# A change to a kernel

A Trainium2 kernel in raw Bass. Each change is traced through the code before it is run; then its result is given, and at the end why.

## The inputs

From the reference program:

~~~python
D_MODEL = 1024
BATCH = 1
SEQ = 256
DEPTH = 2
HEAD_DIM = 64
ROPE_THETA = 10000.0
EPS = 1e-6
Q_BLOCK = 128
A_HEADS = 4
MOBA_BLOCK = 256
MOBA_TOPK = 3
B_HEADS = 8
B_KV_HEADS = 2
WINDOW = 128
C_HEADS = 4
C_HALF = HEAD_DIM // 2
N_BRANCH = 3
D_FF = 2816
CONV_W = 3
A_W = A_HEADS * HEAD_DIM
B_QW = B_HEADS * HEAD_DIM
B_KVW = B_KV_HEADS * HEAD_DIM
C_W = C_HEADS * HEAD_DIM
IN_SIZES = (A_W, A_W, A_W, B_QW, B_KVW, B_KVW, C_W, C_W, C_W, N_BRANCH * D_MODEL)
IN_COLS = sum(IN_SIZES)
SPLIT_POINTS = tuple(np.cumsum(IN_SIZES)[:-1].tolist())
RWKV_HEADS = 8
RWKV_HEAD_DIM = 64
RWKV_WIDTH = RWKV_HEADS * RWKV_HEAD_DIM
DECAY_LORA = 64
AAA_LORA = 64
GATE_LORA = 128
RWKV_GN_EPS = 64e-5
RWKV_COLS = 3 * RWKV_WIDTH + DECAY_LORA + AAA_LORA + GATE_LORA
CONF_WIDTH = 256
CONF_CONV_WIDTH = 31
CONF_COLS = 2 * CONF_WIDTH
SHORT_WIDTH = 256
SHORT_CONV_WIDTH = 3
SHORT_COLS = 3 * SHORT_WIDTH
N_BRANCHES = 3
GATE_COLS = N_BRANCHES * D_MODEL
N_EXPERTS = 8
TOP_K = 2
def setup_inputs(seed=0):
    out = dict(first_inputs(seed))
    for name, value in second_inputs(seed + 1).items():
        if name != "x":
            out[name + "_2"] = value
    return out
def setup_inputs(seed=0):
    import zlib
    import numpy as np
    out = dict(_drawn_inputs(seed))
    spreads = {}
    factors = {'qn_a': 7.883,
     'kn_a': 8.0,
     'qn_b': 8.0,
     'kn_b': 8.0,
     'sinks': 7.046,
     'qn_c': 3.396,
     'kn_c': 3.256,
     'subln': 3.274,
     'conv_b': 4.725,
     'rwkv_w2_2': 8.0,
     'rwkv_a0_2': 5.546,
     'rwkv_k_k_2': 43.535,
     'rwkv_k_a_2': 7.489,
     'rwkv_ln_g_2': 30.483,
     'rwkv_ln_b_2': 29.517,
     'conf_dw_b_2': 5.206,
     'conf_ln_g_2': 21.696,
     'conf_ln_b_2': 23.408}
    for name, (base, spread) in spreads.items():
        noise = np.random.default_rng([zlib.crc32(name.encode()), seed]).standard_normal(out[name].shape)
        drawn = base * np.exp(spread * noise) if base else spread * noise
        out[name] = __import__('jax').numpy.asarray(drawn.astype(out[name].dtype))
    for name, factor in factors.items():
        out[name] = (out[name] * factor).astype(out[name].dtype)
    return out
~~~

## The kernel

This version passes the check below. Parts that the changes do not touch are left out, as marked.

~~~python
from contextlib import ExitStack
import numpy as np
import concourse.bass as bass
from concourse import mybir
F32 = mybir.dt.float32
F32R = mybir.dt.float32r
ALU = mybir.AluOpType
ACT = mybir.ActivationFunctionType
AX = mybir.AxisListType
P = 128
SEQ = 256
TB = SEQ // P
D = 1024
KT = D // P
DEPTH = 2
FF = 2816
FJ = FF // 256
# ... lines 18 to 20 left out
HD = 64
# ... lines 22 to 30 left out
N_IN1 = 21
N_PROJ = 4
N_OUT = 4
# ... lines 34 to 38 left out
FFN_0 = MIX2_0 + MIX2
# ... lines 40 to 47 left out
def ffn_order():
    order = []
    for j in range(FJ):
        order += [("gate", j), ("up", j)]
        if j:
            order.append(("down", j - 1))
    return order + [("down", FJ - 1)]
def moe_order():
    order = []
# ... lines 57 to 63 left out
FFN_UNIT = {key: n for n, key in enumerate(ffn_order())}
class Rotation:
    def __init__(self, early, late, turnover):
        self.at = [i % early if i < turnover else (i - turnover) % late for i in range(FFN)]
# ... lines 68 to 90 left out
        self.at, self.size = {}, 0
    def add(self, name, width):
        self.at[name] = (self.size, width)
# ... lines 94 to 117 left out
        self.now, self.steps, self.kind, self.start = 0, {}, "once", 0
    def done(self, *key):
        key = self._named(key)
        self.now += 1
        self.steps[key] = (self.kind, self.now - self.start)
        return self.sem, 1
    def _value(self, kind, n, lag=0):
# ... lines 125 to 132 left out
    def of(self, *key):
        last = self._named(key)
        key = last if last in self.steps or last in self.known else key
        return self.sem, self._value(*(self.steps.get(key) or self.known.get(key, ("once", 1))))
# ... lines 137 to 143 left out
        self.kind, self.start = "turn", self.now
# ... lines 145 to 149 left out
        self.kind, self.start = "after", self.now
        self.where["turn"], self.where["last"] = self.where["turns"], True
def emit(nc, known, stream, par_d, cst_d, rows_d, x_d, out_d, n_stages):
# ... lines 153 to 155 left out
    with ctx:
# ... lines 157 to 168 left out
        xT = sb("xT", KT * SEQ)
        xT_at = nc.sbuf_base - 4 * KT * SEQ
        gates = sb("gates", 24 * SEQ)
        gates_at = nc.sbuf_base - 4 * 24 * SEQ
        yT = sb("yT", KT * SEQ)
        yT_at = nc.sbuf_base - 4 * KT * SEQ
        small = sb("small", 512)
        mh = sb("minus_half", 1)
        Z = sb("Z", 21504)
        z_at = nc.sbuf_base - 4 * 21504
# ... lines 179 to 186 stand in the diff
        in_hi = rounded("in_hi", 17408, 2 * UNIT)
        ring_lo = rounded("ring_lo", 0, RING * UNIT, ring_at)
        x1_hi, x1_lo = (rounded(n, a, KT * SEQ, base).rearrange("p (k n) -> p k n", k=KT)
                        for n, a, base in (("x1_hi", 0, xT_at), ("x1_lo", 10368, None)))
        mix_hi = rounded("mix_hi", 6144, SPLIT * UNIT)
        first_hi = rounded("first_hi", 0, UNIT)
        gates_lo = rounded("gates_lo", 0, 24 * SEQ, gates_at).rearrange("p (k n) -> p k n", k=24)
        sum_hi = x1_hi
        aside_lo = rounded("aside_lo", 13312, 2 * UNIT)
        out_hi = [rounded(f"out_hi{n}", at, UNIT, base) for n, (at, base) in
                  enumerate(((19456, None), (17408, None), (4096, None), (0, yT_at)))]
# ... lines 198 to 201 left out
        banks = [ctx.enter_context(nc.psum_tensor(f"bank{i}", [P, 512], F32))[:, :] for i in range(8)]
# ... lines 203 to 217 left out
        T = steps("matmul_done")
        A = steps("scalar_done")
        V = steps("vector_done")
# ... lines 221 to 252 left out
            return s_moe_slot[b], e * (16 * MOE_SLOT.uses[b]) + 16 * MOE_SLOT.nth(i)
        def moe_part(w, i):
            b = MOE_PART.at[i]
            if b < SPLIT:
                return w[:, b * UNIT:(b + 1) * UNIT]
# ... lines 258 to 265 stand in the diff
        QK_PAIRS = [(0, 2), (2, 2), (4, 2), (6, 2), (8, 1), (9, 2), (11, 2)]
        JOBS = []
        for h in range(4):
            JOBS.append(("a", h, h // 2, 64 * (h % 2), h // 2, 2 + h // 2, 64 * (h % 2), 64, h * 64))
        for h in range(8):
# ... lines 271 to 279 left out
        PAIR_OF = {c + j: i for i, (c, m) in enumerate(QK_PAIRS) for j in range(m)}
# ... lines 281 to 292 left out
        def norm_cols(i):
            c, m = QK_PAIRS[i]
            return slice(norm_at(c), norm_at(c) + m * TB * tile_heads(c))
        def attention_schedule():
            out, step_at = [], [2 * k for k in STEP_IN]
            def step(half):
# ... lines 299 to 441 left out
        def _(sp):
# ... lines 443 to 459 left out
            for u in range(n_main):
                if HOME[u] in HOME[:u]:
                    user = max(w for w in range(u) if HOME[w] == HOME[u])
                    split = any(f <= user < f + FFN for f in ffn_starts)
                    sp.wait_ge(*(V.of("lo", user) if split else T.of("unit", user)))
# ... lines 465 to 523 left out
        def _(pe):
            where["last"] = False
            mm = nc.tensor.matmul
# ... lines 527 to 537 left out
            def first_unit(src, tag, l, ready, cleared, u, w, x, ahead, weights=None):
                def product(tb, ks):
                    return tokens_split(banks[3], w, x, (tb,), ready=lambda k: V.of("x_lo", tag, l, tb, k), ks=ks,
# ... lines 541 to 547 left out
                turn_block(src, tag, l, 1, ready[1], lambda k: V.of("x_lo", tag, l, 0, k | 1))
                if not ahead and not weights:
                    pe.wait_ge(*V.of("lo", u))
                product(0, range(ahead, KT))
                product(1, range(KT)).then_inc(*T.done("unit", u))
# ... lines 553 to 559 left out
            def features(bank, w, c, ks):
                wv = w.rearrange("p (k n) -> p k n", k=KT)
                for k in ks:
                    r = mm(bank[:, c * SEQ:(c + 1) * SEQ], wv[:, k, c * P:(c + 1) * P], xk[:, k, :],
                           start=(k == 0), stop=(k == KT - 1))
                return r
            def features_split(bank, w, x, halves=(0, 1)):
                for c in halves:
                    for k in range(KT):
                        at = slice(k * 256 + c * P, k * 256 + (c + 1) * P)
                        for a, b in ((0, 0), (0, 1), (1, 0)):
# ... lines 571 to 576 stand in the diff
                    for k in ks:
                        if weights:
                            pe.wait_ge(*weights(k))
                        if ready:
                            pe.wait_ge(*ready(k))
                        for a, b in ((0, 0), (0, 1), (1, 0)):
                            r = mm(bank[:, tb * SEQ:(tb + 1) * SEQ], x[b][:, k, tb * P:(tb + 1) * P],
                                   w[a][:, k * 256:(k + 1) * 256], start=(k == 0 and a == b), stop=(k == KT - 1 and a == 1))
                return r
            def ffn_parts(n):
                return (part(w_hi, n), part(w_lo, n)), (x_hi, x_lo)
            def rows_split(j, n, key):
                last = j == FJ - 1
                order = [(c, tb, half) for c in range(2) for tb in range(TB) for half in range(2)]
                if last:
                    order = [(c, tb, half) for tb in range(TB) for half in range(2) for c in range(2)]
                for c, tb, half in order:
                    for a, b in ((h_hi, w_hi), (h_lo, w_hi), (h_hi, w_lo)):
                        r = mm(banks[2 * tb + half], a[:, j % 2, c, tb * P:(tb + 1) * P],
# ... lines 596 to 601 left out
            def project(l, blk, splits, u0, last_ready, bank_free=None, last_turned=None):
# ... lines 603 to 606 left out
                for n, (c, b) in enumerate(BRANCHES[blk]):
                    bank = banks[4 + n % 4]
# ... lines 609 to 629 left out
            def project_out(l, blk, u0):
# ... lines 631 to 633 left out
                for n, c, tb, half in steps:
# ... lines 635 to 643 left out
                    if (c, tb, half) == (1, 1, 1):
                        r.then_inc(*T.done("unit", u))
# ... lines 646 to 648 left out
            def block1(l):
# ... lines 650 to 655 left out
                def half(n, c):
# ... lines 657 to 665 left out
                    if c:
                        r.then_inc(*T.done("unit", u))
                    if (n, c) == (1, 1):
                        turn_first("b1", l)
                for kind, n in SCHED:
# ... lines 671 to 700 left out
                    elif kind == "score":
# ... lines 702 to 710 left out
                        for late in range(2):
                            for bank, (br, h, ot, ob, qt, kt, base, kk_, vc) in zip(score_banks(n), PAIRS[n]):
                                q = qk[base:base + kk_, qt * SEQ:(qt + 1) * SEQ]
                                k = qk[base:base + kk_, kt * SEQ:(kt + 1) * SEQ]
                                if late:
                                    mm(bank[:, 128:384], q[:, 128:256], k, start=True, stop=True).then_inc(*T.done("score", l, n))
# ... lines 717 to 728 left out
                    elif kind == "value" and values_in(n):
# ... lines 730 to 732 left out
                        for late in range(2):
                            for j in range(2):
                                br, h, ot, ob, qt, kt, base, kk_, vc = PAIRS[n][j] if br_pairs(n) else PAIRS[n - 1 + j][1]
                                dst, turned = banks[3][ob:ob + HD, 0:SEQ], probTs[turned_to(n)][:, j * 384:(j + 1) * 384]
                                if late:
                                    mm(dst[:, 128:256], vtm[:, 1, vc:vc + HD], turned[:, 256:384], start=False, stop=True)\
                                        .then_inc(*T.done("value", l, n))
                                else:
                                    mm(dst, vtm[:, 0, vc:vc + HD], turned[:, 0:256], start=True, stop=False)
                for i in range(2):
# ... lines 743 to 745 left out
                    r = mm(banks[0][:, i * SEQ:(i + 1) * SEQ], ct("ones64"), cs[:, i * SEQ:(i + 1) * SEQ],
                           start=True, stop=True)
                r.then_inc(*T.done("csum", l))
                pe.wait_ge(*A.of("in1", l, N_IN1 - 1))
                pe.wait_ge(*A.of("y", l, 5))
                project(l, "b1", (2, 4, 2), u0 + N_IN1, lambda: pe.wait_ge(*V.of("cnormed", l)))
                project_out(l, "b1", u0 + N_IN1 + N_PROJ)
                f0 = u0 + N_IN1 + N_PROJ + N_OUT
                first_unit(wides["f1"], "f1", l, [V.of("normed", "f1", l, tb) for tb in range(TB)], V.of("x_out", "b1", l, 1),
                           f0, *ffn_parts(0), 6)
                for (kind, j), n in FFN_UNIT.items():
                    u = f0 + n
                    if n == 0:
                        continue
                    pe.wait_ge(*V.of("lo", u))
                    if kind == "down":
# ... lines 762 to 770 stand in the diff
                        turn_first("f1", l)
                        T.same(("gate", l, 0), ("first", "f1", l))
                T.same(("rows", "f1", l, 1, 1), ("unit", u))
            def swiglu():
                first_unit(xr, "f2", 0, [V.of("x1", 0, tb) for tb in range(TB)], V.of("lnres", "ln1", 0, 1), FFN_0, *ffn_parts(0), KT)
                for (kind, j), n in FFN_UNIT.items():
                    u = FFN_0 + n
                    if n == 0:
                        continue
                    pe.wait_ge(*V.of("lo", u))
                    if kind == "down":
# ... lines 782 to 790 stand in the diff
                        turn_first("f2", 0)
                        T.same(("dense_gate", 0), ("first", "f2", 0))
                T.same(("rows", "f2", 0, 1, 1), ("unit", u))
            def rwkv(l, fill, conformer):
                tc = nc.tensor
                def heads_and_chunks(hs):
                    return [(h, slice(64 * c, 64 * c + 64)) for h in hs for c in range(2)]
                fill(START_FILL[0])
                pe.wait_ge(*A.of("tanh", l))
                for x in range(2):
                    for t in range(4):
                        r = mm(banks[2 * x + t // 2][:, (t % 2) * SEQ:(t % 2 + 1) * SEQ],
# ... lines 803 to 808 left out
                for i in range(2):
                    mm(banks[i], ct("ones64"), flat(t3)[:, i * 512:(i + 1) * 512], start=True, stop=True)\
# ... lines 811 to 836 left out
                for p in range(TB):
# ... lines 838 to 894 left out
                    for cc in range(2):
# ... lines 896 to 904 left out
                        for t in range(4):
                            dst = banks[0][ch, t * P:(t + 1) * P]
# ... lines 907 to 920 left out
                        for t in range(4):
                            dst, two = banks[3][:, t * P:(t + 1) * P], slice(t * P, (t + 1) * P)
# ... lines 923 to 925 left out
                        for t in range(4):
                            dst = banks[2][ch, t * P:(t + 1) * P]
# ... lines 928 to 939 left out
            def mixer(l, u0):
# ... lines 941 to 946 left out
                def quarter(n, q):
# ... lines 948 to 952 left out
                    if q == 3:
                        r.then_inc(*T.done("unit", u))
                for n in range(1, 7):
# ... lines 956 to 961 left out
                    features_split(banks[4 + n % 4], (part(mix_hi, n), slot_lo(u0 + n)), (x_hi, x_lo))\
                        .then_inc(*T.done("unit", u0 + n))
# ... lines 964 to 966 left out
                def conformer(step):
                    bank = banks[4 + fill.next_unit() % 4]
# ... lines 969 to 977 left out
                    r.then_inc(*T.done(("confmean", "confvar")[step], l))
# ... lines 979 to 1008 left out
            if n_stages == 4:
# ... lines 1010 to 1015 left out
                mm(three[:, 2, :], ct("ones"), sel[:, 1, 0:8], start=False, stop=True).then_inc(*T.done("places"))
# ... lines 1017 to 1028 left out
                def turn(n, peeled, last=False):
                    where["turn"] = n
                    def up(kind, j):
# ... lines 1032 to 1051 left out
                    def down(j):
# ... lines 1053 to 1057 left out
                        order = [(c, half) for c in range(2) for half in range(2)]
                        if last and j == FJ - 1:
                            order = [(c, half) for half in range(2) for c in range(2)]
# ... lines 1061 to 1118 left out
        def _(sc):
            where["last"] = False
            act_ = nc.scalar.activation
            def xT_out(tag, l, gain):
                for k in (0, 1, 4, 5):
                    sc.wait_ge(*T.of("turned", tag, l, 1, k | 1))
                    src = turn_bank(k)[:, (k % 2) * SEQ:(k % 2 + 1) * SEQ]
                    act_(xk[:, k, :], src, ACT.Copy, scale=pr(gain, k) if gain else 1.0)\
                        .then_inc(*A.done("xT", tag, l))
            def x_block_out(tb, k):
                sc.wait_ge(*T.of("turned", "f2", 1, tb, k | 1))
                at = slice(tb * P, (tb + 1) * P)
                src = turn_bank(k).rearrange("p (c n) -> p c n", c=2)[:, :, at]
                act_(xk[:, k:k + 2, at], src, ACT.Copy).then_inc(*A.done("x_block", tb, k))
            def x_hi_out(tag, l, tb, gain, dst=x_hi, ks=range(KT)):
                for k in ks:
                    at = slice(tb * P, (tb + 1) * P)
# ... lines 1136 to 1138 left out
                    if gain:
                        act_(dst[:, k, at], src[:, k % 2, :], ACT.Copy, scale=pr(gain, k)).then_inc(*A.done("x_hi", tag, l, tb, k))
                    elif k % 2:
                        act_(dst[:, k - 1:k + 1, at], src, ACT.Copy).then_inc(*A.done("x_hi", tag, l, tb, k))
            def tokens_out(tag, l, u):
                sc.wait_ge(*T.of("unit", u))
                act_(first_tokens, banks[3], ACT.Copy).then_inc(*A.done("first_tokens", tag, l))
            def out_split(o0, n, free):
# ... lines 1147 to 1149 left out
                act_(out_hi[n], slot(o0 + n), ACT.Copy).then_inc(*A.done("hi", o0 + n))
            def sum_split(blk, l, n):
                sc.wait_ge(*V.of("merged", blk, l, 8 + n))
                at = 8 * BRANCHES[blk][0][1] + 2 * n
                act_(sum_hi[:, 2 * n:2 * n + 2, :], gk[:, at:at + 2, :], ACT.Copy).then_inc(*A.done("sum_hi", blk, l, n))
            def ffn_split(f0, n):
                sc.wait_ge(*loaded(f0 + n))
                if n >= SPLIT:
# ... lines 1158 to 1172 stand in the diff
                act_(junk[:, at], xr[:, tb, at], ACT.Square, accum_out=sm(f"ss{tag}", 4)[:, 2 * tb + half:2 * tb + half + 1])\
                    .then_inc(*A.done("ss", tag, l, tb, half))
                if half:
                    sc.wait_ge(*A.last())
            def block1(l):
                u0 = l * LAYER1
                def split(n):
                    if n < N_IN1:
                        sc.wait_ge(*loaded(u0 + n))
                        if n >= 3:
                            sc.wait_ge(*T.of("unit", u0 + n - 2))
                        act_(in_half(n) if n else first_hi, slot(u0 + n), ACT.Copy).then_inc(*A.done("hi", u0 + n))
                if l:
                    sc.wait_ge(*T.of("unit", u0 - SPLIT))
                    split(0)
                    sc.wait_ge(*T.of("unit", u0 - 2))
# ... lines 1189 to 1193 left out
                    x_hi_out("b1", l, 0, f"attn_norm{l}", x1_hi, range(2, KT))
                    x_hi_out("b1", l, 1, f"attn_norm{l}", x1_hi)
                else:
# ... lines 1197 to 1202 left out
                    for q in range(4):
                        at = slice(q * 512, (q + 1) * 512)
                        act_(first_hi[:, at], slot(u0)[:, at], ACT.Copy).then_inc(*A.done("hi", u0, q))
                    x_hi_out("b1", l, 1, f"attn_norm{l}", x1_hi)
                    split(1)
                def unit(n):
                    u = u0 + n
                    bank = banks[4 + n % 2] if n else banks[2]
                    sc.wait_ge(*(T.of("unit", u) if n else T.of("first", "b1", l)))
# ... lines 1212 to 1217 left out
                    elif n == 5:
                        act_(qk[:, 8 * SEQ:9 * SEQ], bank[:, 0:SEQ], ACT.Copy, scale=pr(f"q_gain{l}", 8)).then_inc(*A.done("q8", l))
                        act_(squares[:, 8 * SEQ:9 * SEQ], bank[:, 0:SEQ], ACT.Square).then_inc(*A.done("square", l, 8))
                        act_(vb_rows, bank[:, SEQ:2 * SEQ], ACT.Copy).then_inc(*A.done("in1", l, n))
                    elif n < 9:
                        c = QK_TILES[2 * n]
                        act_(squares[:, c * SEQ:(c + 2) * SEQ], bank, ACT.Square).then_inc(*A.done("square", l, c + 1))
# ... lines 1225 to 1230 left out
                for kind, n in SCHED:
# ... lines 1232 to 1271 left out
                    elif kind == "turn":
# ... lines 1273 to 1276 left out
                        if br_pairs(n):
                            act_(to[:, 0:512], banks[2], ACT.Copy).then_inc(*A.done("probT", l, n))
                            for j in range(2):
                                act_(to[:, (4 + j) * P:(5 + j) * P], turned_late(n, j), ACT.Copy)\
                                    .then_inc(*A.done("probT", l, n))
                        else:
                            act_(to[:, (n % 2) * 384:(n % 2 + 1) * 384], banks[2][:, 0:384], ACT.Copy).then_inc(*A.done("probT", l, n))
                    elif kind == "value" and values_in(n):
                        ot = PAIRS[n][0][2]
                        sc.wait_ge(*T.of("value", l, n))
                        act_(yk[:, ot, :], banks[3][:, 0:SEQ], ACT.Copy).then_inc(*A.done("y", l, ot))
                unit(N_IN1 - 1)
                sc.wait_ge(*T.of("csum", l))
                act_(rs[:, 0, :], banks[0], ACT.Sqrt, bias=sm("rms_eps", 1), scale=1.0 / HD).then_inc(*A.done("crms", l))
                o0 = u0 + N_IN1 + N_PROJ
# ... lines 1292 to 1298 left out
                ffn_split(u0 + N_IN1 + N_PROJ + N_OUT, 0)
                for half in range(2):
                    rms_sum("f1", l, 0, half, V.of("x_out", "b1", l, 0, half))
                ffn_split(u0 + N_IN1 + N_PROJ + N_OUT, 1)
                rms_sum("f1", l, 1, 0, V.of("x_out", "b1", l, 1, 0))
                x_hi_out("f1", l, 0, f"mlp_norm{l}", ks=range(2))
                rms_sum("f1", l, 1, 1, V.of("x_out", "b1", l, 1, 1))
                x_hi_out("f1", l, 0, f"mlp_norm{l}", ks=range(2, KT))
                x_hi_out("f1", l, 1, f"mlp_norm{l}")
                def evacuate(kind, j):
# ... lines 1309 to 1315 stand in the diff
                    if j == 0:
# ... lines 1317 to 1323 stand in the diff
                        sc.wait_ge(*V.of("conv", "gate", l, j))
                        act_(act[:, j % 2, :], flat(cg[:, j % 2, :, :]), ACT.Silu).then_inc(*A.done("silu1", l, j))
                with_splits("f1", l, u0 + N_IN1 + N_PROJ + N_OUT, evacuate)
# ... lines 1327 to 1336 stand in the diff
                sc.wait_ge(*A.last())
                act_(lnjunk, xr[:, tb, :], ACT.Square, bias=sm("negmean", 2)[:, tb:tb + 1],
                     accum_out=sm("lnsq", 2)[:, tb:tb + 1]).then_inc(*A.done("lnsq", tag, l, tb))
            def layer_norm_and_hi(tag, l, to, to_l):
# ... lines 1341 to 1346 left out
                x_hi_out(to, to_l, 0, None, ks=range(4, KT))
                x_hi_out(to, to_l, 1, None)
            def mixer(l, u0):
# ... lines 1350 to 1352 left out
                def split(n):
                    sc.wait_ge(*loaded(u0 + n))
                    if n >= SPLIT:
                        sc.wait_ge(*T.of("unit", u0 + n - SPLIT))
                    act_(part(mix_hi, n), slot(u0 + n), ACT.Copy).then_inc(*A.done("hi", u0 + n))
                for n in range(2):
                    sc.wait_ge(*T.of("unit", u0 - SPLIT + n))
# ... lines 1360 to 1365 left out
                sc.wait_ge(*V.of("x_lo", "b2", l, 1, KT - 1))
                xT_out("b2", l, None)
                def unit(n):
                    u = u0 + n
                    bank = banks[4 + n % 4] if n else banks[2]
                    bv = bank.rearrange("p (b n) -> p b n", b=2)
                    sc.wait_ge(*(T.of("unit", u) if n else T.of("first", "b2", l)))
                    if n == 0 and l:
                        sc.wait_ge(*T.of("unit", FFN_0 + FFN - 1))
                    if n == 0 and l == 0:
                        sc.wait_ge(*V.of("conv", "up", DEPTH - 1, FJ - 1))
# ... lines 1377 to 1382 left out
                    elif n < 12:
                        dst = conf[:, 0:2, :] if n == 7 else short[:, 2 * (n - 9):2 * (n - 9) + 2, :]
                        act_(dst, bv, ACT.Copy).then_inc(*A.done("in2", l, n))
# ... lines 1386 to 1417 left out
                for n, x in enumerate((2, 2, 0, 0, 1, 1)):
                    sc.wait_ge(*T.of("tm", l, n))
                    act_(tm[:, x, n % 2, :], banks[2 + n % 2], ACT.Copy).then_inc(*A.done("tm", l, n))
                fill(START_FILL[3])
                for p in range(TB):
                    fill(GRAM_FILL)
                    for lv in range(5):
                        for g in range(2):
# ... lines 1426 to 1428 left out
                            act_(lev[:, hs, :], got, ACT.Copy).then_inc(*A.done("lev", l, p, lv, g))
# ... lines 1430 to 1442 left out
                    for cc in range(2):
# ... lines 1444 to 1446 left out
                        act_(xs[ch, :], banks[0][ch, :], ACT.Copy).then_inc(*A.done("xs", l, c))
                        fill(sum(CHUNK_FILL[:2]))
                        sc.wait_ge(*T.of("o", l, c))
                        act_(rwo[ch, p, :], banks[2][ch, :], ACT.Copy).then_inc(*A.done("o", l, c))
# ... lines 1451 to 1482 left out
            if n_stages == 4:
                mixer(1, MIX2_1)
                for i in range(2):
                    sc.wait_ge(*moe_loaded(i, 0))
                    act_(moe_part(w_hi, i), moe_slot(i), ACT.Copy).then_inc(*A.done("first_hi", i))
# ... lines 1488 to 1491 left out
                for i in range(2):
                    sc.wait_ge(*T.of("gather0", i))
                    act_(flat(xe_hi[:, 4 * i:4 * i + 4, :]), banks[2 + i], ACT.Copy).then_inc(*A.done("xe0", i))
                def y_high(half, key):
                    act_(y_hi[:, half * 512:(half + 1) * 512], banks[half], ACT.Copy, scale=sm("slot_weight", 1)).then_inc(*key)
                def turn(n, peeled, last=False):
                    where["turn"] = n
                    order = moe_order()
                    def hT(j):
# ... lines 1501 to 1503 left out
                        elif not peeled:
                            sc.wait_ge(*T.before("moe_down", FJ - 1))
                        act_(hT_hi[:, j % 2, :], banks[6][:, 0:256], ACT.Copy).then_inc(*A.done("hT", j))
                    for half in range(2):
                        at = slice(half * 512, (half + 1) * 512)
                        if peeled:
                            act_(y_rows[:, half:half + 1], ct("ones", 0, 1), ACT.Copy).then_inc(*A.done("y", half))
                        else:
                            sc.wait_ge(*T.before("moe_down", FJ - 1))
                            act_(y_rows[:, at], banks[half], ACT.Copy).then_inc(*A.done("y", half))
                    for i in range(2, FFN + 2):
                        at = i % FFN
                        if i < FFN or not last:
# ... lines 1517 to 1522 left out
                            act_(moe_part(w_hi, at), moe_slot(at), ACT.Copy).then_inc(*A.done("moe_hi", at))
                        kind, j = order[i - 2]
                        if kind == "far":
# ... lines 1526 to 1528 left out
                            elif not peeled:
                                sc.wait_ge(*V.before("moe_hidden", FJ - 1))
                            act_(act_m[:, j % 2, :], banks[4 + j % 2][:, 0:256], ACT.Silu).then_inc(*A.done("moe_silu", j))
# ... lines 1532 to 1537 left out
                        if (kind, j) == ("down", FJ - 3):
                            for x in range(0 if last else 2):
                                sc.wait_ge(*T.of("gather", x))
                                act_(flat(xe_hi[:, 4 * x:4 * x + 4, :]), banks[2 + x], ACT.Copy).then_inc(*A.done("xe", x))
# ... lines 1542 to 1557 left out
        def _(ve):
# ... lines 1559 to 1570 left out
            def x_block_out(tb, k):
                ve.wait_ge(*T.of("turned", "f2", 1, tb, k | 1))
                at = slice(tb * P, (tb + 1) * P)
                src = turn_bank(k).rearrange("p (c n) -> p c n", c=2)[:, :, at]
                v.tensor_copy(xk[:, k:k + 2, at], src).then_inc(*V.done("x_block", tb, k))
            def x_lo_out(tag, l, tb, gain, hi=x_hi, lo=x_lo, ks=range(KT)):
                for k in ks:
                    at = slice(tb * P, (tb + 1) * P)
                    src = turn_bank(k).rearrange("p (c n) -> p c n", c=2)[:, :, at]
                    if k % 2 == 0:
                        ve.wait_ge(*A.of("x_hi", tag, l, tb, k | 1))
                    if gain:
                        v.scalar_tensor_tensor(out=lo[:, k, at], in0=src[:, k % 2, :], scalar=pr(gain, k),
                                               in1=hi[:, k, at].bitcast(F32), op0=ALU.mult, op1=ALU.subtract)\
                            .then_inc(*V.done("x_lo", tag, l, tb, k))
                    elif k % 2 == 0:
                        v.tensor_tensor(lo[:, k:k + 2, at], src, hi[:, k:k + 2, at].bitcast(F32), ALU.subtract)\
                            .then_inc(*V.done("x_lo", tag, l, tb, k))
                    else:
                        V.same(("x_lo", tag, l, tb, k), ("x_lo", tag, l, tb, k - 1))
# ... lines 1591 to 1598 left out
                                ALU.subtract).then_inc(*V.done("sum_lo", blk, l, n))
            def ffn_split(f0, n):
                ve.wait_ge(*A.of("hi", f0 + n))
                if n >= SPLIT:
# ... lines 1603 to 1614 stand in the diff
                    ve.wait_ge(*T.of(*key[1]))
                v.tensor_copy(flat(h_hi[:, j % 2, :, :]), h).then_inc(*V.done("h_hi"))
                own()
                v.tensor_tensor(flat(h_lo[:, j % 2, :, :]), h, flat(h_hi[:, j % 2, :, :]).bitcast(F32), ALU.subtract)\
# ... lines 1619 to 1663 left out
            def merge(blk, l, ns=range(12)):
                first = BRANCHES[blk][0][1]
                for n in ns:
# ... lines 1667 to 1669 left out
                    if blk == "b1":
                        ve.wait_ge(*A.of("in1", l, N_IN1 - 1))
# ... lines 1672 to 1679 left out
            def block1(l):
# ... lines 1681 to 1829 left out
                o0 = u0 + N_IN1 + N_PROJ
# ... lines 1831 to 1840 left out
                f0 = u0 + N_IN1 + N_PROJ + N_OUT
                ffn_split(f0, 0)
                def second_split(i):
                    if i:
                        for q in ((0, 1) if i == 4 else (i + 1,) if i < 3 else ()):
                            at = slice(q * 512, (q + 1) * 512)
                            ve.wait_ge(*A.of("hi", f0 + 1))
                            v.tensor_tensor(part(w_lo, 1)[:, at], slot(f0 + 1)[:, at], part(w_hi, 1)[:, at].bitcast(F32),
                                            ALU.subtract).then_inc(*V.done("lo", f0 + 1))
                rms_norm("f1", l, ("b1", l), f"mlp_norm{l}", x_hi, x_lo, second_split)
                def evacuate(kind, j):
                    if kind == "down":
# ... lines 1853 to 1859 stand in the diff
                            d = dst[:, j % 2, c, lag:SEQ]
                            v.scalar_tensor_tensor(out=d, in0=bank[:, c * SEQ:(c + 1) * SEQ - lag],
                                                   scalar=pr(f"conv_w{l}", tap * 44 + c0 + 2 * j + c), in1=d,
                                                   op0=ALU.mult, op1=ALU.add).then_inc(*V.done("conv", kind, l, j))
                        own()
                    if kind == "up":
                        ve.wait_ge(*A.of("silu1", l, j))
# ... lines 1867 to 1882 stand in the diff
                def add_half(tb, half):
                    ve.wait_ge(*ready(tb, half))
                    add(tb, half, lnsum[:, 2 * tb + half:2 * tb + half + 1]).then_inc(*V.done("lnres", tag, l, tb))
                def add_and_sum(tb):
# ... lines 1887 to 1908 left out
                if by_half:
                    for tb in range(TB):
                        add_half(tb, 0)
                    for step in (add_and_sum, centre):
# ... lines 1913 to 1948 left out
            def mixer(l, u0):
# ... lines 1950 to 1973 left out
                def shift(n):
                    ve.wait_ge(*A.of("unshift", l, n))
                    bank = banks[4 + n % 4] if n else banks[2]
# ... lines 1977 to 2003 left out
                v.tensor_tensor(flat(a_), flat(kk), flat(t2), ALU.mult).then_inc(*V.done("at", l))
# ... lines 2005 to 2201 left out
            if n_stages == 4:
# ... lines 2203 to 2342 left out
                def turn(n, peeled, last=False):
                    where["turn"] = n
                    order = moe_order()
# ... lines 2346 to 2349 left out
                    for i in range(2, FFN + 2):
# ... lines 2351 to 2356 left out
                        if kind == "far":
# ... lines 2358 to 2360 left out
                            elif not peeled:
                                ve.wait_ge(*T.before("turned_hidden", FJ - 1))
# ... lines 2363 to 2592 left out
def lay_out(x):
    stream, par = np.empty((N_UNITS, P, UNIT), np.float32), {}
    at = [0]
# ... lines 2596 to 2598 left out
    def put_ffn(gate, up, down):
        gate, up, down = features_units(gate), features_units(up), rows_units(down)
        for kind, j in ffn_order():
            put({"gate": gate, "up": up, "down": down}[kind][j:j + 1])
    def put_expert(gate, up, down):
        pair, down = paired_units(gate, up), rows_units(down)
        for kind, j in moe_order():
            put(down[j:j + 1] if kind == "down" else pair[j, int(kind == "far")][None])
    for l in range(DEPTH):
# ... lines 2608 to 2619 left out
        two = lambda n: np.tile(x[n][l], 2).reshape(P, 1)
# ... lines 2621 to 2667 left out
~~~

## The check

Each version is built for the chip and then run in the instruction-level simulator with its race detector on. The run must end, and the outputs must be finite and agree with the reference within bounds. A version can fail by a data race, a semaphore race, a deadlock, NaN or inf, wrong values, a read of memory that it has not written, or a refusal by the build. The simulator fills memory that was never written with NaN and refuses most reads of bytes that still belong to an earlier tile.

## Change 1, to the kernel above

~~~diff
--- before.py
+++ after.py
@@ -179,8 +179,8 @@
         def rounded(name, at, width, base=None):
             return nc.alloc_sbuf_tensor_at(name, [P, width], F32R, offset=(z_at if base is None else base) + 4 * at)[:, :]
         w_hi, w_lo = rounded("w_hi", 0, SPLIT * UNIT), rounded("w_lo", SPLIT * UNIT, SPLIT * UNIT)
-        x_hi, x_lo = (rounded(n, a, KT * SEQ).rearrange("p (k n) -> p k n", k=KT)
-                      for n, a in (("x_hi", 13440), ("x_lo", 15488)))
+        x_both = rounded("x_both", 13440, 2 * KT * SEQ).rearrange("p (x k n) -> p x k n", x=2, k=KT)
+        x_hi, x_lo = x_both[:, 0, :, :], x_both[:, 1, :, :]
         h_hi, h_lo = (rounded(n, a, 1024).rearrange("p (b c n) -> p b c n", b=2, c=2)
                       for n, a in (("h_hi", 17536), ("h_lo", 18560)))
         w_hi_3, w_lo_3 = rounded("w_hi_3", 17408, UNIT), rounded("w_lo_3", 17408 + UNIT, UNIT)
@@ -258,8 +258,16 @@
             return w_hi_3 if w is w_hi else w_lo_3
         def turn_bank(k):
             return banks[(0, 1, 6, 7)[k // 2]]
-        def ffn_bank(kind, j):
-            return banks[2] if (kind, j) == ("gate", 0) else banks[4 + 2 * (j % 2) + (kind == "up")]
+        def wide(kind, j):
+            return kind != "down" and (kind, j) not in (("gate", 0), ("up", FJ - 1))
+        def wide_banks(kind):
+            return banks[4:6] if kind == "gate" else banks[6:8]
+        def low_part(kind):
+            return gates[:, 5120 + 512 * (kind == "up"):5120 + 512 * (kind == "up") + 512]
+        def summed(kind):
+            return gates[:, 4096 + 512 * (kind == "up"):4096 + 512 * (kind == "up") + 512]
+        def ffn_tile(kind, j):
+            return summed(kind) if wide(kind, j) else banks[2 if kind == "gate" else 6]
         def cols3(i):
             return slice(i * P, (i + 1) * P)
         QK_TILES = {0: 0, 1: 1, 2: 2, 3: 3, 6: 4, 7: 5, 8: 6, 9: 7, 10: 8, 12: 9, 13: 10, 14: 11, 15: 12}
@@ -571,6 +579,19 @@
                             r = mm(bank[:, c * SEQ:(c + 1) * SEQ], w[a][:, at], x[b][:, k, :],
                                    start=(k == 0 and a == b), stop=(k == KT - 1 and a == 1))
                 return r
+            def features_wide(two, w):
+                for c in range(2):
+                    for k in range(KT):
+                        at = slice(k * 256 + c * P, k * 256 + (c + 1) * P)
+                        mm(two[c], w[0][:, at], x_both[:, :, k, :], start=(k == 0), stop=False)
+                        r = mm(two[c][:, SEQ:2 * SEQ], w[1][:, at], x_hi[:, k, :], start=False, stop=(k == KT - 1))
+                return r
+            def ffn_in(kind, j, n, l):
+                if j - 1 > (kind == "gate") - 1:
+                    pe.wait_ge(*V.of("summed", kind, l, j - 1))
+                if wide(kind, j):
+                    return features_wide(wide_banks(kind), ffn_parts(n)[0])
+                return features_split(ffn_tile(kind, j), *ffn_parts(n))
             def tokens_split(bank, w, x, blocks=(0, 1), ready=None, ks=range(KT), weights=None):
                 r = None
                 for tb in blocks:
@@ -762,9 +783,7 @@
                         pe.wait_ge(*V.of("hidden1", l, j))
                         r = rows_split(j, n, ("f1", l))
                     else:
-                        if j >= 2:
-                            pe.wait_ge(*V.of("conv", kind, l, j - 2))
-                        r = features_split(banks[4 + 2 * (j % 2) + (kind == "up")], *ffn_parts(n))
+                        r = ffn_in(kind, j, n, l)
                     r.then_inc(*T.done("unit", u))
                     T.same((kind, l, j), ("unit", u))
                     if n == 1:
@@ -782,9 +801,7 @@
                         pe.wait_ge(*V.of("dense_hidden", j))
                         r = rows_split(j, n, ("f2", 0))
                     else:
-                        if j >= 2:
-                            pe.wait_ge(*V.of("dense_hidden", j - 2))
-                        r = features_split(banks[4 + 2 * (j % 2) + (kind == "up")], *ffn_parts(n))
+                        r = ffn_in(kind, j, n, "f2")
                     r.then_inc(*T.done("unit", u))
                     T.same(("dense_" + kind, j), ("unit", u))
                     if n == 1:
@@ -1158,15 +1175,24 @@
                     sc.wait_ge(*T.of("unit", f0 + n - SPLIT))
                 act_(part(w_hi, n), slot(f0 + n), ACT.Copy).then_inc(*A.done("hi", f0 + n))
             def with_splits(tag, l, f0, evacuate):
-                for n, step in enumerate(ffn_order()):
+                def low_out(kind, j):
+                    if not wide(kind, j):
+                        return
+                    sc.wait_ge(*T.of("unit", f0 + FFN_UNIT[(kind, j)]))
+                    if wide(kind, j - 1) and j:
+                        sc.wait_ge(*V.of("summed", kind, "f2" if tag == "f2" else l, j - 1))
+                    for c in range(2):
+                        act_(low_part(kind)[:, c * SEQ:(c + 1) * SEQ], wide_banks(kind)[c][:, SEQ:2 * SEQ], ACT.Copy)\
+                            .then_inc(*A.done("low", kind, "f2" if tag == "f2" else l, j))
+                order = ffn_order()
+                for n, step in enumerate(order):
                     if n + 2 < FFN:
                         ffn_split(f0, n + 2)
                     if n == 0:
                         tokens_out(tag, l, f0)
                         continue
-                    if n == 1:
-                        evacuate("gate", 0)
-                    evacuate(*step)
+                    low_out(*step)
+                    evacuate(*order[n - 1])
             def rms_sum(tag, l, tb, half, ready):
                 sc.wait_ge(*ready)
                 at = slice(half * 512, (half + 1) * 512)
@@ -1309,7 +1335,7 @@
                     if kind == "down":
                         return
                     dst, c0 = (cg, 0) if kind == "gate" else (cv, 22)
-                    sc.wait_ge(*T.of(kind, l, j))
+                    sc.wait_ge(*(V.of("summed", kind, l, j) if wide(kind, j) else T.of(kind, l, j)))
                     if j >= 2:
                         sc.wait_ge(*V.of("hidden1", l, j - 2))
                         sc.wait_ge(*A.of("silu1", l, j - 2))
@@ -1317,7 +1343,7 @@
                         sc.wait_ge(*T.of("unit", u0 + N_IN1 + N_PROJ + N_OUT - 1))
                     for c in range(2):
                         ch = c0 + 2 * j + c
-                        act_(dst[:, j % 2, c, :], ffn_bank(kind, j)[:, c * SEQ:(c + 1) * SEQ],
+                        act_(dst[:, j % 2, c, :], ffn_tile(kind, j)[:, c * SEQ:(c + 1) * SEQ],
                              ACT.Identity, scale=pr(f"conv_w{l}", 2 * 44 + ch), bias=pr(f"conv_b{l}", ch))\
                             .then_inc(*A.done("tap2", kind, l, j))
                     if kind == "up":
@@ -1327,10 +1353,10 @@
             def swiglu():
                 def evacuate(kind, j):
                     if kind == "gate":
-                        sc.wait_ge(*T.of("dense_gate", j))
+                        sc.wait_ge(*(V.of("summed", "gate", "f2", j) if wide(kind, j) else T.of("dense_gate", j)))
                         if j >= 2:
                             sc.wait_ge(*V.of("dense_hidden", j - 2))
-                        act_(act[:, j % 2, :], ffn_bank(kind, j), ACT.Silu).then_inc(*A.done("dense_silu", j))
+                        act_(act[:, j % 2, :], ffn_tile(kind, j), ACT.Silu).then_inc(*A.done("dense_silu", j))
                 with_splits("f2", 0, FFN_0, evacuate)
             def layer_norm_sum(tag, l, tb):
                 sc.wait_ge(*V.of("negmean", tag, l, tb))
@@ -1603,12 +1629,22 @@
                     ve.wait_ge(*T.of("unit", f0 + n - SPLIT))
                 v.tensor_tensor(part(w_lo, n), slot(f0 + n), part(w_hi, n).bitcast(F32), ALU.subtract)\
                     .then_inc(*V.done("lo", f0 + n))
-            def with_splits(f0, evacuate):
-                for n, step in enumerate(ffn_order()):
+            def with_splits(l, f0, evacuate):
+                def sum_wide(kind, j):
+                    if not wide(kind, j):
+                        return
+                    ve.wait_ge(*A.of("low", kind, l, j))
+                    for c in range(2):
+                        at = slice(c * SEQ, (c + 1) * SEQ)
+                        v.tensor_tensor(summed(kind)[:, at], wide_banks(kind)[c][:, 0:SEQ], low_part(kind)[:, at], ALU.add)\
+                            .then_inc(*V.done("summed", kind, l, j))
+                order = ffn_order()
+                for n, step in enumerate(order):
                     if n + 2 < FFN:
                         ffn_split(f0, n + 2)
-                    for s in ([("gate", 0), ("up", 0)] if n == 1 else [step] if n else []):
-                        evacuate(*s)
+                    if n:
+                        sum_wide(*step)
+                        evacuate(*order[n - 1])
             def hidden_parts(h, j, key):
                 own()
                 if j >= 2:
@@ -1853,7 +1889,7 @@
                         return
                     dst, c0 = (cg, 0) if kind == "gate" else (cv, 22)
                     ve.wait_ge(*A.of("tap2", kind, l, j))
-                    bank = ffn_bank(kind, j)
+                    bank = ffn_tile(kind, j)
                     for tap in (1, 0):
                         lag = 2 - tap
                         for c in range(2):
@@ -1867,16 +1903,16 @@
                         h = flat(hid[:, j % 2, :, :])
                         v.tensor_tensor(h, act[:, j % 2, :], flat(cv[:, j % 2, :, :]), ALU.mult).then_inc(*V.done("h"))
                         hidden_parts(h, j, (("hidden1", l, j), ("down", l, j - 2)))
-                with_splits(u0 + N_IN1 + N_PROJ + N_OUT, evacuate)
+                with_splits(l, u0 + N_IN1 + N_PROJ + N_OUT, evacuate)
             def swiglu():
                 def evacuate(kind, j):
                     if kind == "up":
                         ve.wait_ge(*A.of("dense_silu", j))
-                        ve.wait_ge(*T.of("dense_up", j))
+                        ve.wait_ge(*(V.of("summed", "up", "f2", j) if wide(kind, j) else T.of("dense_up", j)))
                         h = flat(hid[:, j % 2, :, :])
-                        v.tensor_tensor(h, act[:, j % 2, :], banks[4 + 2 * (j % 2) + 1], ALU.mult).then_inc(*V.done("h"))
+                        v.tensor_tensor(h, act[:, j % 2, :], ffn_tile(kind, j), ALU.mult).then_inc(*V.done("h"))
                         hidden_parts(h, j, (("dense_hidden", j), ("dense_down", j - 2)))
-                with_splits(FFN_0, evacuate)
+                with_splits("f2", FFN_0, evacuate)
             def layer_norm(tag, l, out_key, ready, add, lo=None, by_half=False):
                 lnsum, negmean, ms = sm("lnsum", 4), sm("negmean", 2), sm("ms", 2)
                 lnx = lnxs[0] if tag == "ln1" else lnxs[1 + l]
~~~

### Trace

1. Hunks in order.
- `x_both` replaces the two allocations of `x_hi` and `x_lo`, which become views of it.
- `wide`, `wide_banks`, `low_part`, `summed` and `ffn_tile` replace `ffn_bank`. They touch banks 2 and 4 to 7, and columns 4096 to 6143 of `gates`.
- `features_wide` and `ffn_in` are new on PE, with waits on `summed`.
- Two PE loops call `ffn_in` in place of the old waits on `conv` and `dense_hidden`.
- ACT `with_splits` gains `low_out` and evacuates one step late.
- ACT evacuations wait on `summed` and read `ffn_tile`.
- Vector `with_splits` gains `sum_wide`, also one step late, and the Vector evacuations read `ffn_tile`.

2. Does `x_both` move data? KT*SEQ is 2048. The old ranges were 13440..15487 and 15488..17535; the new range is 13440..17535, with x=0 first. The bytes match, and `h_hi` still starts at 17536. Each view is [128, 8, 256] in F32R, as before.

3. Is the new matmul legal and right? `mm(two[c], w[0][:, at], x_both[:, :, k, :], start=(k == 0), stop=False)` streams 2×256 = 512 columns into one 512-column fp32 bank. That is exactly the limit the Trainium skill's TensorE page gives. Columns 0..255 collect w_hi·x_hi and 256..511 collect w_hi·x_lo. The second matmul adds w_lo·x_hi into 256..511.

At k=0 the start flag clears the bank's bits and then sets those of all 512 columns. The `start=False` matmul after it therefore accumulates, and no later start falls in that bank during the unit. Columns 0..255 never receive a stop flag, but the Trainium skill's PSUM page says the last flag has no observable effect on hardware. The operand is [128, 2, 256] against an output of [128, 512]. The element counts agree; whether the builder insists on equal ranks is not printed. This remains a small doubt.

4. Which tiles are wide? FJ is 11. `wide` excludes down, gate 0 and up 10. Gates 1..10 use banks 4 and 5, and ups 0..9 use banks 6 and 7. Gate 0 stays in bank 2 and up 10 uses bank 6.

5. Does up 0 hit banks 6 and 7 while the turned x is still read there? `turn_bank` covers 0, 1, 6 and 7. Gate 0's products wait on `V.of("x_lo", tag, l, tb, k)` for every k of both blocks, and `x_lo_out` waits for the matching `x_hi`. Both readers are therefore finished before gate 0 completes, and PE issues up 0 afterwards. Those same waits cover all of `x_both`.

6. Are the banks released on reuse? `if j - 1 > (kind == "gate") - 1` gives gate j≥2 and up j≥1. Gate 2 waits for summed gate 1, up 1 for summed up 0, and up 10 for summed up 9. All of those keys exist. The key is posted twice, but `steps[key]` keeps the last count, so both halves are meant. `sum_wide` itself waits for the second `low` post. PE's wait thus covers ACT's reads as well as Vector's, and ACT and Vector do not read a wide bank together. Bank 2 returns in `rows_split` for down 0, after hidden 0, which follows every read of gate 0.

7. Loop order: 0 g0, 1 u0, 2 g1, 3 u1, 4 d0, 5 g2, 6 u2, 7 d1, up to 29 g10, 30 u10, 31 d9, 32 d10. Vector runs as follows.
- n=1: sum u0, evacuate g0.
- n=2: sum g1, evacuate u0.
- n=3: sum u1, evacuate g1.
- n=4: evacuate u1.
- n=5: sum g2, evacuate d0 (nothing).
- n=30: no sum, evacuate g10.
- n=31: evacuate u10.
- n=32: evacuate d9 (nothing).

Down 10 is never evacuated here, but a down does nothing in these functions.

8. Is `summed` overwritten early? Sum u1 at n=3 follows the evacuation of u0 at n=2. That evacuation waited on `A.of("tap2", ...)`, so ACT's read is over, and its conv reads end with `own()`. Sum g2 at n=5 follows g1's evacuation at n=3. In the dense case ACT's Silu reads summed gate 1; Vector's evacuation of u1 at n=4 waits on `A.of("dense_silu", j)` before sum g2. The dense up read is Vector's own, after a wait on `summed`, and `own()` in `hidden_parts` follows it. Middle trip: sum g3 at n=8 follows u2's evacuation at n=7. No early overwrite arises.

9. Is `low_part` overwritten early? `if wide(kind, j - 1) and j:` makes u1 wait for summed u0 and g2 for summed g1. g1 skips the wait because g0 is narrow and wrote no low part. u0 is the first use. For j=0, `wide("up", -1)` is true, but `and j` blocks the lookup.

10. Can the queues deadlock? Three split slots fit below 13440, so split n+2 waits for unit n-1.
- ACT at n=2: split 4 (unit 1), low g1 (unit 2), then tap2 u0 (summed u0, posted at Vector n=1). PE's unit 2 needs only `lo` 2.
- Unit 3 needs summed u0. Unit 4, d0, needs hidden 0 from Vector n=2.
- At n=5 split 7 waits for unit 4, whose hidden 0 is already behind. Low g2 needs unit 5, whose summed g1 came at n=2.
- At n=7 hidden 2 waits for down 0, unit 4. Unit 7, d1, needs hidden 1 from n=4.
- At n=31 the evacuation of u10 needs unit 30, which needs summed u9, posted at n=27. Unit 32 follows hidden 10.

The one-step delay never puts a needed sum behind its consumer. ACT's `silu1` wait on conv gate j is met one Vector trip earlier.

11. Are the reused columns of `gates` free? The width is 6144; `summed` takes 4096..5119 and `low_part` 5120..6143, disjoint. The first low write waits for unit f0+1, after PE's projection work, so merged gates and their low parts have been consumed by then. What else aliases `gates` in the feed-forward stage (`cg`, `cv`, `act`, `hid`, `first_tokens`) is in lines left out. The two halves start exactly above 4096, which is what four 1024-column buffers would occupy, but the lines do not show this. On exit, the last reads of `summed` precede hidden 10, the last rows and thus the next block.

12. Other operands. `low_out` is ACT from PSUM to SBUF in fp32. `sum_wide` has one PSUM and one SBUF input, within the one-PSUM-input limit the Trainium skill gives for VectorE. `ffn_tile` returns [128, 512] in either memory, and its slices by c match. Keys agree: PE, ACT and Vector all use l for "f1" and "f2" for the dense layer. The sum equals the former three products, grouped differently in fp32.

13. Weighing: nothing printed leads to a failure. The riskiest new access is up 0's write to banks 6 and 7, closed by the `x_lo` waits in `first_unit`; next is the reuse of `summed`, closed by the `tap2` and `dense_silu` waits. Remaining doubts are hidden aliases of `gates` and the rank of the new moving operand. The forecast is a pass.

Verdict before the run: it passes the check (chance of passing: 80 in 100).

### Result

The version passed the check. It also gave the right result on a Trainium2 chip.

## Why change 1 passed

A near version read memory that it had not written, or went out of bounds:

~~~text
RuntimeError: Attempt to read data for sbuf tensor x_both_53 (id: 22) accessed memory that's potentially conflicting with
  - x_hi_51 (line 180, 
~~~

From that version to this one:

~~~diff
--- before.py
+++ after.py
@@ -180,7 +180,6 @@
             return nc.alloc_sbuf_tensor_at(name, [P, width], F32R, offset=(z_at if base is None else base) + 4 * at)[:, :]
         w_hi, w_lo = rounded("w_hi", 0, SPLIT * UNIT), rounded("w_lo", SPLIT * UNIT, SPLIT * UNIT)
-        x_hi, x_lo = (rounded(n, a, KT * SEQ).rearrange("p (k n) -> p k n", k=KT)
-                      for n, a in (("x_hi", 13440), ("x_lo", 15488)))
         x_both = rounded("x_both", 13440, 2 * KT * SEQ).rearrange("p (x k n) -> p x k n", x=2, k=KT)
+        x_hi, x_lo = x_both[:, 0, :, :], x_both[:, 1, :, :]
         h_hi, h_lo = (rounded(n, a, 1024).rearrange("p (b c n) -> p b c n", b=2, c=2)
                       for n, a in (("h_hi", 17536), ("h_lo", 18560)))
~~~

The place most easily broken is the new moving operand in `features_wide`, `x_both[:, :, k, :]`. One read spans both halves, while the producers write through `x_hi` and `x_lo`, for instance `v.scalar_tensor_tensor(out=lo[:, k, at]`.

What keeps it right is `x_hi, x_lo = x_both[:, 0, :, :], x_both[:, 1, :, :]`. The two names are views of one allocation, so writes and the wide read go under the same tensor.

The near version kept two separate allocations, at 13440 and 15488, and laid `x_both` over them. KT × SEQ is 2048, so the bytes were identical: 13440 to 15487 and 15488 to 17535. The simulator still stopped. Its message names the pair: a read of `x_both_53` is "potentially conflicting with" `x_hi_51`.

The deciding rule comes from that message and the stated check, not from a skill page: most reads through one allocation of bytes that still belong to another are refused, this one included. The only lines that differ are these declarations, so order and data flow are not the cause.

The near version on a chip: not run. Its addresses equal those of the passing version, which was right on a chip, so the refusal is likely the checker's alone.

The trace in hindsight. Step 2 is the nearest to the deciding point: it compares the ranges (2048 columns each, 13440 to 17535), and step 1 notes that the old names "become views of it". Yet step 2 rests on "The bytes match", which holds for the refused version too. It never asks under which allocation the bytes are written and read.

The PSUM reuse and overwrite risks of steps 5 to 10 are closed mostly on printed lines; some of the block 0 products in `first_unit` and the value of `SPLIT` stand in lines left out. Step 11 rests on left-out lines for what else lies in `gates`, and its "four 1024-column buffers" is a guess. The pass settles for this run the doubts about those aliases and about the rank of the moving operand in step 3; the chip result was right as well.

To carry over. When a change adds one wide operand over buffers that other names write, check that the old names are views of the new allocation; for most reads of bytes written through a separate allocation, equal addresses do not satisfy this simulator.
